# A change to a kernel

A Trainium2 kernel in raw Bass. Each change is traced through the code before it is run; then its result is given, and at the end why.

## The inputs

From the reference program:

~~~python
D_MODEL = 2048
BATCH = 1
SEQ = 256
DEPTH = 2
CHUNK = 64
RET_WIDTH = D_MODEL // 2
RET_HEADS = 4
RET_HEAD_DIM = RET_WIDTH // RET_HEADS
ROPE_BASE = 10000.0
RET_GN_EPS = 1e-5
RWKV_WIDTH = D_MODEL - RET_WIDTH
RWKV_HEAD_DIM = 64
RWKV_HEADS = RWKV_WIDTH // RWKV_HEAD_DIM
RWKV_LN_EPS = 64e-5
DECAY_RANK = _rwkv_lora_rank(1.8, 0.5)
ICLR_RANK = _rwkv_lora_rank(1.8, 0.5)
VRES_RANK = _rwkv_lora_rank(1.3, 0.5)
GATE_RANK = _rwkv_lora_rank(0.6, 0.8)
RET_IN = 4 * RET_WIDTH
RWKV_IN = 3 * RWKV_WIDTH + DECAY_RANK + ICLR_RANK + GATE_RANK
EVEN_IN = RET_IN + RWKV_IN
LRU_WIDTH = D_MODEL
LRU_BLOCK = 256
LRU_BLOCKS = LRU_WIDTH // LRU_BLOCK
CONV_WIDTH = 4
LRU_C = 8.0
D_FF = 4 * D_MODEL
NORM_EPS = 1e-6
N_EVEN = (DEPTH + 1) // 2
N_ODD = DEPTH // 2
kernel_name = 'hybrid_retention_rwkv7_rglru_trunk'
~~~

The reference program's inputs, by name, type and shape:

~~~text
x: float32 [1, 256, 2048]
ev_norm: float32 [1, 2048]
ev_w_in: float32 [1, 2048, 7456]
ev_w_out: float32 [1, 2048, 2048]
rw_mu: float32 [1, 3360]
rw_w0: float32 [1, 1024]
rw_w2: float32 [1, 64, 1024]
rw_a0: float32 [1, 1024]
rw_a2: float32 [1, 64, 1024]
rw_g2: float32 [1, 160, 1024]
rw_k_k: float32 [1, 1024]
rw_k_a: float32 [1, 1024]
rw_r_k: float32 [1, 16, 64]
rw_lnx_w: float32 [1, 1024]
rw_lnx_b: float32 [1, 1024]
rw_v0: float32 [0, 1024]
rw_v1: float32 [0, 1024, 32]
rw_v2: float32 [0, 32, 1024]
od_norm: float32 [1, 2048]
od_w_in: float32 [1, 2048, 4096]
od_conv_w: float32 [1, 4, 2048]
od_conv_b: float32 [1, 2048]
od_gx_w: float32 [1, 8, 256, 256]
od_gx_b: float32 [1, 2048]
od_ga_w: float32 [1, 8, 256, 256]
od_ga_b: float32 [1, 2048]
od_lam: float32 [1, 2048]
od_w_out: float32 [1, 2048, 2048]
ff_norm: float32 [2, 2048]
ff_w1: float32 [2, 2048, 8192]
ff_w2: float32 [2, 8192, 2048]
final_norm: float32 [2048]
~~~

## The kernel

This version passes the check below. Parts that the changes do not touch are left out, as marked.

~~~python
from contextlib import ExitStack
import concourse.bass as bass
from concourse import mybir
ALU = mybir.AluOpType
ACT = mybir.ActivationFunctionType
AX_X = mybir.AxisListType.X
F32 = mybir.dt.float32
F32R = mybir.dt.float32r
P = 128
T = 256
HALVES = T // P
D = 2048
KT = D // P
WIDE = 512
# ... lines 15 to 17 left out
CHUNK = 64
NCHUNK = T // CHUNK
RET_W = 1024
RET_HEADS = 4
RW_BLOCKS = 8
LEVELS = 6
# ... lines 24 to 30 left out
RW_EPS = 64e-5
DECAY_C = 0.6065306597126334
# ... lines 33 to 40 left out
CIDENT, CONES, CLEVEL, CSTRICT, CINCL, CSEG = 0, 128, 256, 256 + 128 * LEVELS, 384 + 128 * LEVELS, 448 + 128 * LEVELS
NCONST = CSEG + 256
def trunk(nc, x_in, params, consts, cossin, rdecay, ev_w_in, ev_w_out, rw_w2, rw_a2, rw_g2, od_w_in, gx_w, ga_w,
          od_w_out, ff_w1, ff_w2, final_norm, out):
    ctx = ExitStack()
    with ctx:
        def sb(name, shape, dt=F32, scope=ctx):
            return scope.enter_context(nc.sbuf_tensor(name, shape, dt))
        sems = {}
        def sem(name):
            if name not in sems:
                sems[name] = ctx.enter_context(nc.semaphore(name))
            return sems[name]
# ... lines 54 to 76 left out
        con = lasting("con", [P, NCONST])
# ... lines 78 to 80 left out
        stg = lasting("stg", [P, 2, HALVES, WIDE])
# ... lines 82 to 88 left out
        hidB_hi, hidB_lo = (at_b(n, [P, KT // 2, T], F32R) for n in ("hidB_hi", "hidB_lo"))
# ... lines 90 to 92 left out
        rw = Region(early.at)
        lora_in = rw("lora_in", [P, 4, T])
        lora_w = rw("lora_w", [P, 3, P])
        half_bias = rw("half_bias", [P, 2, RW_BLOCKS])
        def diagonal(name):
            return rw(name, [P, NCHUNK, P])
        v_bd, beta_bd, key_bd, kappa_bd = (diagonal(n) for n in ("v_bd", "beta_bd", "key_bd", "kappa_bd"))
        v_tok, key_tok, beta_tok = (diagonal(n) for n in ("v_tok", "key_tok", "beta_tok"))
        level_a, inv_t, seen_v = (diagonal(n) for n in ("level_a", "inv_t", "seen_v"))
        seen_y = rw("seen_y", [P, 2, NCHUNK, CHUNK])
# ... lines 103 to 108 stand in the diff
        table_d = rt("table_d", [P, 2, HALVES, T])
        table_cs = rt("table_cs", [P, HALVES, 2, P])
        rot_q, rot_k = (rt(n, [P, 4, HALVES, P]) for n in ("rot_q", "rot_k"))
# ... lines 112 to 122 left out
        acc = [ctx.enter_context(nc.psum_tensor(f"acc{i}", [P, WIDE], F32)) for i in range(4)]
        tp = [ctx.enter_context(nc.psum_tensor(f"tp{i}", [P, WIDE], F32)) for i in range(4)]
        def pcol(name, k):
            return par[:, COLS[name][0] + k:COLS[name][0] + k + 1]
        def xT(kt):
# ... lines 128 to 132 left out
        hi_ready, lo_ready, unit_used = sem("hi_ready"), sem("lo_ready"), sem("unit_used")
        t_done = [sem("t_done0"), sem("t_done1")]
        x_landed, x_updated, ssq_done = sem("x_landed"), sem("x_updated"), sem("ssq_done")
        stg_written, squared, t_hi, lhs_ready, z_ready = (sem("stg_written"), sem("squared"), sem("t_hi"),
# ... lines 137 to 145 left out
        def split_hi(act, n, j, wide=WIDE):
            act.wait_ge(raw_landed[j % RING], 16 * (2 * n + j // RING + 1))
            wait_count(act, unit_used, 8 * n + j - RING + 1)
            act.activation(w_hi[:, j % RING, :, 0:wide], raw[:, j % RING, :, 0:wide], ACT.Copy).then_inc(hi_ready, 1)
        def split_lo(dve, n, j, wide=WIDE):
            dve.wait_ge(hi_ready, 8 * n + j + 1)
            dve.tensor_tensor(w_lo[:, j % RING, :, 0:wide], raw[:, j % RING, :, 0:wide],
                              w_hi[:, j % RING, :, 0:wide], ALU.subtract).then_inc(lo_ready, 1)
        def multiply_part(pe, n, part, lhs, bank, wide=WIDE):
            j, kt, h = part // 4, part // 2, part % 2
            if part % 4 == 0:
                pe.wait_ge(lo_ready, 8 * n + j + 1)
            hi, lo = lhs(kt)
            o, tok = acc[2 * bank + h][:, 0:wide], slice(h * P, (h + 1) * P)
            wh, wl = w_hi[:, j % RING, kt % KU, 0:wide], w_lo[:, j % RING, kt % KU, 0:wide]
            nc.tensor.matmul(o, hi[:, tok], wh, start=(kt == 0), stop=False)
            nc.tensor.matmul(o, hi[:, tok], wl, start=False, stop=False)
            last = nc.tensor.matmul(o, lo[:, tok], wh, start=False, stop=(kt == KT - 1))
            if part % 4 == 3:
                last.then_inc(unit_used, 1)
# ... lines 166 to 294 left out
        def dve_finish_norm(dve, g):
            if g["post"] == "x" and g["col"] == 3 * WIDE and g.get("summed", True):
                dve.wait_ge(std_ready, g["norm"])
                dve.reciprocal(rstd[:, :], rstd[:, :]).then_inc(rstd_ready, 1)
# ... lines 299 to 325 left out
        def residual(c, k, gain, q=0, last=True):
            return dict(n=c["n"] + k, bank=k % 2, post="x", col=k * WIDE, transposed=last and gain is not None, gain=gain,
                        summed=last, wide=WIDE, tused=c["tused"][k % 2] + k // 2, xu=c["xu"] + k, xs=c["xs"] + k,
                        thi=c["thi"] + 4 * k, lhs=c["lhs"] + 4 * k, tp=(lhs_ready, c["lhs"] + 4 * max(k - 1, 0)),
                        norm=c["norm"] + 1)
        def mlp_group(c, q, g, gain):
            n, lhs0 = c["n"] + 8 * q, c["lhs"] + 8 * q
            if g < 4:
                free = (x_updated, c["xu"] + 4 * (q - 1) + g + 3) if g < 2 else (stg_written, 2 * (c["stg"] + 4 * q + g - 1))
                return dict(n=n + g, bank=g % 2, post="square", g=g, wide=WIDE, free=free, need=(c["lhs"] - 4, c["lhs"]),
                            tused=c["tused"][g % 2] + 2 * q + g // 2, stg=c["stg"] + 4 * q + g, hid=c["hid"] + 4 * q + g,
                            thi=c["thi"] + 8 * q + 2 * g, lhs=lhs0 + 2 * g, tp=(lhs_ready, lhs0 + 2 * max(g - 1, 0)),
                            norm=c["norm"])
# ... lines 339 to 345 left out
        def mlp(role, eng, layer, c, prev, gain):
            w1, w2 = ff_w1[layer], ff_w2[layer]
            def part(q, g, prev):
# ... lines 349 to 357 left out
            for g in range(1, 8):
                part(QUARTERS - 1, g, mlp_group(c, QUARTERS - 1, g - 1, gain))
            return mlp_group(c, QUARTERS - 1, 7, gain)
        def after_mlp(c, gain):
            t = 4 if gain else 0
            return dict(n=c["n"] + 32, tused=[v + 8 + t // 2 for v in c["tused"]], stg=c["stg"] + 16, hid=c["hid"] + 16,
                        xu=c["xu"] + 16, xs=c["xs"] + 4, thi=c["thi"] + 32 + 4 * t, lhs=c["lhs"] + 32 + 4 * t,
                        norm=c["norm"] + 1)
# ... lines 366 to 374 stand in the diff
            return dve.tensor_copy(z_lora[0:32, 2, :], bank[0:32, 0:T])
        LORA = dict(n=0, bank=0, post="z", wide=LORA_W, free=None, need=(12, 16), tused=2, stg=0, norm=1,
# ... lines 377 to 393 left out
        RET_N, RET_STG = 7, 7
        def once(eng, name, count):
            eng.wait_ge(sem(name), count)
        class Own:
            def __init__(self, eng, name, it=0, per=0):
                self.eng, self.sem, self.base, self.per, self.k = eng, sem(name), it * per, per, 0
            def __call__(self, ins):
                self.k += 1
                ins.then_inc(self.sem, 1)
                self.eng.wait_ge(self.sem, self.base + self.k)
# ... lines 404 to 415 stand in the diff
        def rwkv_zero(dve):
            for t in (v_bd, beta_bd, key_bd, kappa_bd):
                dve.memset(t[:, :, :], 0.0).then_inc(sem("rw_zeroed"), 1)
            for t in (lora_in[64:128, 0, :], lora_in[0:64, 1, :], lora_in[32:64, 3, :], lora_in[64:128, 3, :],
# ... lines 420 to 432 stand in the diff
                dve.tensor_scalar(half_bias[:, i, :], par[:, c0:c0 + RW_BLOCKS], 0.5, None, ALU.mult)\
                   .then_inc(sem("half_bias_ready"), 1)
            once(dve, "z_ready", 14)
# ... lines 436 to 460 stand in the diff
                else:
# ... lines 462 to 507 stand in the diff
                              ALU.mult).then_inc(sem("seen_ready"), 1)
# ... lines 509 to 533 stand in the diff
                    dve.scalar_tensor_tensor(new, tp[0][:, 0:P], end, scaled[:, :], ALU.mult, ALU.add)\
# ... lines 535 to 653 stand in the diff
                mm(tp[2][:, c * P:(c + 1) * P], key_bd[:, c, :], kappa_bd[:, c, :])
                mm(tp[3][:, c * CHUNK:(c + 1) * CHUNK], beta_bd[:, c, :], rho)
                last = mm(tp[3][:, T + c * CHUNK:T + (c + 1) * CHUNK], key_bd[:, c, :], rho)
            last.then_inc(sem("products_done"), 1)
            pe.wait_ge(sem("tokens_ready"), 3 * p + 1)
# ... lines 659 to 683 stand in the diff
                for c in range(NCHUNK):
                    last = mm(tp[1][:, c * P:(c + 1) * P], key_bd[:, c, :], beta_bd[:, c, :])
                last.then_inc(sem("inv_t_done"), 1)
                if l < LEVELS - 1:
# ... lines 688 to 693 stand in the diff
                s, v = state[:, c % 2, :], v_tok[:, c, :]
                if c:
# ... lines 696 to 705 stand in the diff
                    mm(tp[0][:, 0:P], beta_tok[:, c, :], u_bd[:, :], first=False).then_inc(sem("state_done"), 1)
                y = tp[1][:, c * CHUNK:(c + 1) * CHUNK]
                if c:
                    mm(y, s, chunks(rho_t)[:, c, :], last=False)
# ... lines 710 to 745 stand in the diff
            return ret_tok[:, group, :, c0:c1] if half is None else ret_tok[:, group, half, c0:c1]
        def rotate(eng, kind, rot, name):
            cos, sin = table_cs[:, :, 0, :], table_cs[:, :, 1, :]
            products, done = sem(name + "_products"), sem(name + "_rotated")
            for h in range(RET_HEADS):
                t1, t2 = ret_view(kind, h, part=0), ret_view(kind, h, part=1)
                if h:
                    eng.wait_ge(done, 2 * h)
# ... lines 754 to 756 left out
                eng.tensor_tensor(t1, rot[:, 0, :, :], rot[:, 1, :, :], ALU.subtract).then_inc(done, 1)
                eng.tensor_tensor(t2, rot[:, 2, :, :], rot[:, 3, :, :], ALU.add).then_inc(done, 1)
        RET_DONE = 2 * (RET_STG + 8)
        def retention(role, eng):
# ... lines 761 to 772 left out
            elif role == "dve":
# ... lines 774 to 776 left out
                for s in range(RET_HEADS + 2):
# ... lines 778 to 785 left out
                    if 0 <= h < RET_HEADS:
# ... lines 787 to 792 left out
                        eng.tensor_scalar(rdev[:, :], rmean[:, :, 1], RET_EPS, None, ALU.add).then_inc(sem("ret_variance"), 1)
# ... lines 794 to 802 left out
                    if h >= 0:
                        once(eng, "ret_hi", h + 1)
                        eng.tensor_tensor(hidA_lo[:, 2 * h:2 * h + 2, :],
                                          tp[2 * (h % 2)][:, :].rearrange("p (c t) -> p c t", c=2),
                                          hidA_hi[:, 2 * h:2 * h + 2, :], ALU.subtract).then_inc(sem("ret_split"), 1)
# ... lines 808 to 873 left out
        def out_projection(role, eng, c, w, gain, free, tp_first, need, prev=None):
# ... lines 875 to 889 left out
        C_ODD = after_mlp(C_MLP0, "od_norm")
# ... lines 891 to 1085 left out
        block = ctx.enter_context(nc.Block())
# ... lines 1087 to 1133 left out
    cols = [np.eye(P), same]
# ... lines 1135 to 1150 left out
    decay = np.where(seen[None], np.exp(lg[:, None, None] * np.abs(n - m)[None]), 0.0) / 16.0
# ... lines 1152 to 1180 left out
~~~

## The check

Each version is built for the chip and then run in the instruction-level simulator with its race detector on. The run must end, and the outputs must be finite and agree with the reference within bounds. A version can fail by a data race, a semaphore race, a deadlock, NaN or inf, wrong values, a read of memory that it has not written, or a refusal by the build. The simulator fills memory that was never written with NaN and refuses most reads of bytes that still belong to an earlier tile.

## Change 1, to the kernel above

~~~diff
--- before.py
+++ after.py
@@ -103,6 +103,7 @@
         state = rw("state", [P, 2, P])
         scaled, rhs_u, u_bd = (rw(n, [P, P]) for n in ("scaled", "rhs_u", "u_bd"))
         decay = rw("decay", [P, NCHUNK, CHUNK + 1])
+        decay_end = rw("decay_end", [P, NCHUNK])
         extra = rw("extra", [P, 4, T])
         rt = Region(early.at)
         qT, kT = rt("qT", [P, 8, T]), rt("kT", [P, 8, T])
@@ -366,9 +367,9 @@
         z_lora = extra
         def tile(t, i):
             return t[:, i // 4, (i // 2) % 2, (i % 2) * T:(i % 2 + 1) * T]
-        k_t, r_t, v_t, kk_t, b_t, km_t, sq_t, nrm_t = (tile(stg, i) for i in range(8))
+        out_t, cen_t, csq_t, kk_t, b_t, km_t, sq_t, nrm_t = (tile(stg, i) for i in range(8))
         rho_t, em_t = junk[:, 0:T], junk[:, T:2 * T]
-        thw_t, sum_t, iclr_t, outg_t = (extra[:, i, :] for i in range(4))
+        thw_t, sum_t, iclr_t, bon_t = (extra[:, i, :] for i in range(4))
         def lora_move(dve, c, bank):
             if c == 0:
                 return dve.tensor_copy(z_lora[:, 0:2, :], bank[:, :].rearrange("p (c t) -> p c t", c=2))
@@ -404,12 +405,17 @@
             def end(self):
                 assert not self.per or self.k == self.per, self.k
         HEADS = ((slice(0, 64), slice(0, 64)), (slice(64, 128), slice(64, 128)))
+        R_BLOCK, K_BLOCK, V_BLOCK = 0, RW_BLOCKS, 2 * RW_BLOCKS
         def chunks(t):
             return t.rearrange("p (c t) -> p c t", c=NCHUNK)
+        def in_chunks(t):
+            return t.rearrange("p (c n) -> p c n", c=NCHUNK)
         def over_chunks(col, wide=P):
             return con[:, col:col + wide].rearrange("p (o n) -> p o n", o=1).broadcast_to((P, NCHUNK, wide))
         def pcol_at(name, p):
             return par[:, bass.ds(p + COLS[name][0], 1)]
+        def z_at(p, block):
+            return z[:, bass.ds(p + block, 1), :].rearrange("p o t -> p (o t)")
         def mix_difference(dve, own, dst, src, rows=P):
             dve.tensor_tensor(dst[0:rows, 1:T], src[0:rows, 0:T - 1], src[0:rows, 1:T], ALU.subtract).then_inc(own, 1)
             dve.tensor_scalar(dst[0:rows, 0:1], src[0:rows, 0:1], -1.0, None, ALU.mult).then_inc(own, 1)
@@ -420,13 +426,14 @@
                       lora_w[32:64, 2, :], lora_w[64:128, 2, :]):
                 dve.memset(t, 0.0).then_inc(sem("rw_zeroed"), 1)
             dve.memset(decay[:, :, 0:1], 1.0).then_inc(sem("rw_zeroed"), 1)
-        def load_lora(pool, p):
-            landed = sem("lora_landed")
+        def load_front_lora(pool, p):
             cols = bass.ds(p * P, P)
-            pool.dma_start(lora_w[0:64, 0, :], rw_w2[:, cols]).then_inc(landed, 16)
-            pool.dma_start(lora_w[64:128, 0, :], rw_a2[:, cols]).then_inc(landed, 16)
-            pool.dma_start(lora_w[:, 1, :], rw_g2[0:P, cols]).then_inc(landed, 16)
-            pool.dma_start(lora_w[0:32, 2, :], rw_g2[P:P + 32, cols]).then_inc(landed, 16)
+            pool.dma_start(lora_w[0:64, 0, :], rw_w2[:, cols]).then_inc(sem("front_lora_landed"), 16)
+            pool.dma_start(lora_w[64:128, 0, :], rw_a2[:, cols]).then_inc(sem("front_lora_landed"), 16)
+        def load_gate_lora(pool, p):
+            cols = bass.ds(p * P, P)
+            pool.dma_start(lora_w[:, 1, :], rw_g2[0:P, cols]).then_inc(sem("gate_lora_landed"), 16)
+            pool.dma_start(lora_w[0:32, 2, :], rw_g2[P:P + 32, cols]).then_inc(sem("gate_lora_landed"), 16)
         def rwkv_prepare_dve(dve):
             for i, name in enumerate(("w0", "a0")):
                 c0 = COLS[name][0]
@@ -436,25 +443,142 @@
             rows = (P, P, 32)
             for i, (dst, n) in enumerate(zip((kk_t, b_t, km_t), rows)):
                 mix_difference(dve, sem("lora_difference"), dst, z_lora[:, i, :], n)
-            for i, (dst, dif, n) in enumerate(zip((k_t, r_t, v_t), (kk_t, b_t, km_t), rows)):
+            for i, (dst, dif, n) in enumerate(zip((out_t, cen_t, csq_t), (kk_t, b_t, km_t), rows)):
                 once(dve, "lora_difference", 2 * i + 2)
                 mu = par[0:n, COLS["mu"][0] + 24 + i:COLS["mu"][0] + 25 + i]
                 dve.scalar_tensor_tensor(dst[0:n], dif[0:n], mu, z_lora[0:n, i, :], ALU.mult, ALU.add)\
                    .then_inc(sem("lora_mixed"), 1)
-            once(dve, "lora_inputs", 4)
         def rwkv_prepare_act(act):
             once(act, "rw_zeroed", 11)
             once(act, "lora_mixed", 3)
             done = sem("lora_inputs")
-            act.activation(lora_in[0:64, 0, :], k_t[0:64], ACT.Tanh).then_inc(done, 1)
-            act.activation(lora_in[64:128, 1, :], k_t[64:128], ACT.Copy).then_inc(done, 1)
-            act.activation(lora_in[:, 2, :], r_t, ACT.Sigmoid).then_inc(done, 1)
-            act.activation(lora_in[0:32, 3, :], v_t[0:32], ACT.Sigmoid).then_inc(done, 1)
+            act.activation(lora_in[0:64, 0, :], out_t[0:64], ACT.Tanh).then_inc(done, 1)
+            act.activation(lora_in[64:128, 1, :], out_t[64:128], ACT.Copy).then_inc(done, 1)
+            act.activation(lora_in[:, 2, :], cen_t, ACT.Sigmoid).then_inc(done, 1)
+            act.activation(lora_in[0:32, 3, :], csq_t[0:32], ACT.Sigmoid).then_inc(done, 1)
             once(act, "half_bias_ready", 2)
-        def rwkv_pool(pool, p, load):
-            if load:
-                pool.wait_ge(sem("lora_done"), p + 1)
-                load_lora(pool, p + 1)
+        def dve_front_mix(dve, q):
+            if not isinstance(q, int) or q:
+                dve.wait_ge(sem("kappa_ready"), 7 * q)
+                dve.wait_ge(sem("bonus_in"), q)
+            else:
+                once(dve, "lora_mixed", 3)
+            dif = sem("difference")
+            for t, block in ((kk_t, K_BLOCK), (b_t, R_BLOCK), (km_t, V_BLOCK)):
+                mix_difference(dve, dif, t, z_at(q, block))
+            for i, (t, block) in enumerate(((kk_t, K_BLOCK), (b_t, R_BLOCK), (km_t, V_BLOCK))):
+                dve.wait_ge(dif, 6 * q + 2 * i + 2)
+                dve.scalar_tensor_tensor(z_at(q, block), t, pcol_at("mu", q + block), z_at(q, block), ALU.mult, ALU.add)\
+                   .then_inc(sem("mixed"), 1)
+        def dve_front_decay(dve, own, q):
+            dve.wait_ge(sem("tanh_ready"), 2 * q + 1)
+            own(dve.tensor_scalar(thw_t, thw_t, 1.0, None, ALU.add))
+            dve.tensor_tensor_scan(sum_t, con[:, CSEG:CSEG + T], thw_t, 0.0, ALU.mult, ALU.add)\
+               .then_inc(sem("log_decay_ready"), 1)
+            dve.wait_ge(sem("tanh_ready"), 2 * q + 2)
+            own(dve.tensor_scalar(iclr_t, iclr_t, 0.5, 0.5, ALU.mult, ALU.add))
+            dve.wait_ge(sem("mixed"), 3 * q + 3)
+            own(dve.tensor_scalar(km_t, iclr_t, -1.0, pcol_at("k_a", q), ALU.add, ALU.mult))
+            own(dve.scalar_tensor_tensor(km_t, km_t, 1.0, z_at(q, K_BLOCK), ALU.add, ALU.mult))
+        def dve_front_sum(dve, q):
+            dve.wait_ge(sem("kk_sum_done"), q + 1)
+            dve.tensor_scalar(nrm_t, acc[0][:, 0:T], 1e-24, None, ALU.max).then_inc(sem("kk_sum_read"), 1)
+        def dve_front_kk(dve, own, q):
+            dve.wait_ge(sem("kk_root_ready"), q + 1)
+            own(dve.reciprocal(nrm_t, nrm_t))
+            own(dve.scalar_tensor_tensor(kk_t, z_at(q, K_BLOCK), pcol_at("k_k", q), nrm_t, ALU.mult, ALU.mult))
+            own(dve.tensor_tensor(b_t, kk_t, iclr_t, ALU.mult))
+            own.end()
+        def dve_front_keys(dve, q):
+            dve.wait_ge(sem("decay_ready"), 2 * q + 2)
+            for a, b in HEADS:
+                dve.tensor_tensor(beta_bd[a, :, b], chunks(b_t[a]), chunks(em_t[a]), ALU.mult).then_inc(sem("kappa_ready"), 1)
+            for a, b in HEADS:
+                dve.tensor_tensor(key_bd[a, :, b], chunks(km_t[a]), chunks(em_t[a]), ALU.mult).then_inc(sem("kappa_ready"), 1)
+            dve.scalar_tensor_tensor(sq_t, z_at(q, R_BLOCK), pcol_at("r_k", q), km_t, ALU.mult, ALU.mult)\
+               .then_inc(sem("bonus_in"), 1)
+        def dve_front_kappa(dve, q):
+            for a, b in HEADS:
+                dve.tensor_tensor(kappa_bd[a, :, b], chunks(kk_t[a]), decay[a, :, 0:CHUNK], ALU.mult).then_inc(sem("kappa_ready"), 1)
+        def dve_front_rho(dve, q):
+            dve.tensor_tensor(chunks(rho_t), chunks(z_at(q, R_BLOCK)), decay[:, :, 1:CHUNK + 1], ALU.mult)\
+               .then_inc(sem("kappa_ready"), 1)
+        def act_front_square(act, q):
+            act.wait_ge(sem("mixed"), 3 * q + 3)
+            act.activation(b_t, z_at(q, K_BLOCK), ACT.Square, scale=pcol_at("k_k", q)).then_inc(sem("kk_square"), 1)
+        def act_front_tanh(act, q):
+            act.wait_ge(sem("lora_done"), q + 1)
+            act.activation(thw_t, acc[1][:, 0:T], ACT.Tanh, scale=0.5,
+                           bias=half_bias[:, 0, bass.ds(q, 1)]).then_inc(sem("tanh_ready"), 1)
+            act.activation(iclr_t, acc[1][:, T:2 * T], ACT.Tanh, scale=0.5,
+                           bias=half_bias[:, 1, bass.ds(q, 1)]).then_inc(sem("tanh_ready"), 1)
+        def act_front_exp(act, q):
+            act.wait_ge(sem("log_decay_ready"), q + 1)
+            act.activation(decay[:, :, 1:CHUNK + 1], chunks(sum_t), ACT.Exp, scale=-DECAY_C / 2).then_inc(sem("decay_ready"), 1)
+            act.activation(em_t, sum_t, ACT.Exp, scale=DECAY_C / 2).then_inc(sem("decay_ready"), 1)
+        def act_front_root(act, q):
+            act.wait_ge(sem("kk_sum_read"), q + 1)
+            act.activation(nrm_t, nrm_t, ACT.Sqrt).then_inc(sem("kk_root_ready"), 1)
+        def act_front_v(act, q):
+            for a, b in HEADS:
+                act.activation(v_bd[a, :, b], chunks(z_at(q, V_BLOCK)[a]), ACT.Copy).then_inc(sem("v_ready"), 1)
+        def mm(out, lhsT, rhs, first=True, last=True):
+            return nc.tensor.matmul(out, lhsT, rhs, start=first, stop=last)
+        ones = con[:, CONES:CONES + P]
+        def pe_front_lora(pe, q):
+            pe.wait_ge(sem("front_lora_landed"), 32 * (q + 1))
+            if not isinstance(q, int) or q:
+                pe.wait_ge(sem("tanh_ready"), 2 * q)
+            mm(acc[1][:, 0:T], lora_w[:, 0, :], lora_in[:, 0, :])
+            mm(acc[1][:, T:2 * T], lora_w[:, 0, :], lora_in[:, 1, :]).then_inc(sem("lora_done"), 1)
+        def pe_front_sum(pe, q):
+            if not isinstance(q, int) or q > 1:
+                pe.wait_ge(sem("gated"), q - 1)
+            pe.wait_ge(sem("kk_square"), q + 1)
+            mm(acc[0][:, 0:T], ones, b_t).then_inc(sem("kk_sum_done"), 1)
+        def pe_mean(pe, n):
+            pe.wait_ge(sem("bonus_ready"), n + 1)
+            pe.wait_ge(sem("out_copied"), n + 1)
+            mm(acc[0][:, 0:T], ones, out_t).then_inc(sem("mean_done"), 1)
+        def pe_variance(pe, n):
+            pe.wait_ge(sem("gate_lora_landed"), 32 * (n + 1))
+            pe.wait_ge(sem("centred_square"), n + 1)
+            mm(acc[0][:, 0:T], ones, csq_t)
+            mm(acc[0][:, T:2 * T], lora_w[:, 1, :], lora_in[:, 2, :], last=False)
+            mm(acc[0][:, T:2 * T], lora_w[:, 2, :], lora_in[:, 3, :], first=False).then_inc(sem("variance_done"), 1)
+        def dve_centre(dve, n):
+            if not isinstance(n, int) or n:
+                dve.wait_ge(sem("rw_split"), n)
+            dve.wait_ge(sem("mean_done"), n + 1)
+            dve.scalar_tensor_tensor(cen_t, acc[0][:, 0:T], -1.0 / CHUNK, out_t, ALU.mult, ALU.add).then_inc(sem("centred"), 1)
+        def act_centre_square(act, n):
+            act.wait_ge(sem("centred"), n + 1)
+            act.activation(csq_t, cen_t, ACT.Square).then_inc(sem("centred_square"), 1)
+        def dve_variance(dve, n):
+            dve.wait_ge(sem("variance_done"), n + 1)
+            dve.tensor_scalar(csq_t, acc[0][:, 0:T], 1.0 / CHUNK, RW_EPS, ALU.mult, ALU.add).then_inc(sem("variance_ready"), 1)
+        def act_deviation(act, n):
+            act.wait_ge(sem("variance_ready"), n + 1)
+            act.activation(csq_t, csq_t, ACT.Sqrt).then_inc(sem("deviation_ready"), 1)
+        def dve_gate(dve, n):
+            own = Own(dve, "norm_own", n, 4)
+            dve.wait_ge(sem("deviation_ready"), n + 1)
+            own(dve.reciprocal(csq_t, csq_t))
+            own(dve.tensor_tensor(cen_t, cen_t, csq_t, ALU.mult))
+            own(dve.tensor_scalar(cen_t, cen_t, pcol_at("lnx_w", n), pcol_at("lnx_b", n), ALU.mult, ALU.add))
+            dve.wait_ge(sem("bonus_ready"), n + 1)
+            own(dve.tensor_tensor(cen_t, cen_t, bon_t, ALU.add))
+            dve.tensor_tensor(cen_t, cen_t, acc[0][:, T:2 * T], ALU.mult).then_inc(sem("gated"), 1)
+            own.end()
+        def act_result_hi(act, n):
+            act.wait_ge(sem("gated"), n + 1)
+            act.activation(hidB_hi[:, bass.ds(n, 1), :].rearrange("p o t -> p (o t)"), cen_t, ACT.Copy).then_inc(sem("rw_hi"), 1)
+        def dve_result_lo(dve, n):
+            dve.wait_ge(sem("rw_hi"), n + 1)
+            dve.tensor_tensor(hidB_lo[:, bass.ds(n, 1), :].rearrange("p o t -> p (o t)"), cen_t,
+                              hidB_hi[:, bass.ds(n, 1), :].rearrange("p o t -> p (o t)"), ALU.subtract)\
+               .then_inc(sem("rw_split"), 1)
+        def rwkv_pool(pool, p, gate, front):
             for l in range(1, LEVELS):
                 if l == 1:
                     pool.wait_ge(sem("inv_start"), p + 1)
@@ -462,46 +586,25 @@
                     pool.wait_ge(sem("y_done"), 5 * p + l - 1)
                 pool.tensor_tensor(level_a[:, :, :], v_bd[:, :, :], over_chunks(CLEVEL + l * P), ALU.mult)\
                     .then_inc(sem("level_ready"), 1)
-        def rwkv_dve(dve, p):
-            n = RET_N + p
-            own = Own(dve, "dve_own", p, 13)
-            split_lo(dve, n, 0)
-            dif = sem("difference")
-            for i, (dst, blk) in enumerate(((kk_t, 8), (b_t, 0), (km_t, 16))):
-                mix_difference(dve, dif, dst, z[:, bass.ds(p + blk, 1), :].rearrange("p o t -> p (o t)"))
-            for i, (dst, d, blk) in enumerate(((k_t, kk_t, 8), (r_t, b_t, 0), (v_t, km_t, 16))):
-                dve.wait_ge(dif, 6 * p + 2 * i + 2)
-                dve.scalar_tensor_tensor(dst, d, pcol_at("mu", p + blk), z[:, bass.ds(p + blk, 1), :]
-                                         .rearrange("p o t -> p (o t)"), ALU.mult, ALU.add).then_inc(sem("mixed"), 1)
-            split_lo(dve, n, 1)
-            dve.wait_ge(sem("kk_sum_done"), p + 1)
-            dve.tensor_scalar(nrm_t, tp[0][:, 0:T], 1e-24, None, ALU.max).then_inc(sem("kk_sum_read"), 1)
-            dve.wait_ge(sem("tanh_ready"), 2 * p + 1)
-            own(dve.tensor_scalar(thw_t, thw_t, 1.0, None, ALU.add))
-            dve.tensor_tensor_scan(sum_t, con[:, CSEG:CSEG + T], thw_t, 0.0, ALU.mult, ALU.add)\
-               .then_inc(sem("log_decay_ready"), 1)
-            dve.wait_ge(sem("tanh_ready"), 2 * p + 2)
-            own(dve.tensor_scalar(iclr_t, iclr_t, 0.5, 0.5, ALU.mult, ALU.add))
-            own(dve.tensor_scalar(km_t, iclr_t, -1.0, pcol_at("k_a", p), ALU.add, ALU.mult))
-            own(dve.scalar_tensor_tensor(km_t, km_t, 1.0, k_t, ALU.add, ALU.mult))
-            dve.wait_ge(sem("kk_root_ready"), p + 1)
-            own(dve.reciprocal(nrm_t, nrm_t))
-            own(dve.scalar_tensor_tensor(kk_t, k_t, pcol_at("k_k", p), nrm_t, ALU.mult, ALU.mult))
-            own(dve.tensor_tensor(b_t, kk_t, iclr_t, ALU.mult))
-            split_lo(dve, n, 2)
-            dve.wait_ge(sem("decay_ready"), 2 * p + 2)
-            for a, b in HEADS:
-                dve.tensor_tensor(kappa_bd[a, :, b], chunks(kk_t[a]), decay[a, :, 0:CHUNK], ALU.mult).then_inc(sem("kappa_ready"), 1)
-            dve.tensor_tensor(chunks(rho_t), chunks(r_t), decay[:, :, 1:CHUNK + 1], ALU.mult).then_inc(sem("kappa_ready"), 1)
-            for a, b in HEADS:
-                dve.tensor_tensor(beta_bd[a, :, b], chunks(b_t[a]), chunks(em_t[a]), ALU.mult).then_inc(sem("kappa_ready"), 1)
-            for a, b in HEADS:
-                dve.tensor_tensor(key_bd[a, :, b], chunks(km_t[a]), chunks(em_t[a]), ALU.mult).then_inc(sem("kappa_ready"), 1)
-            dve.scalar_tensor_tensor(sq_t, r_t, pcol_at("r_k", p), km_t, ALU.mult, ALU.mult).then_inc(sem("bonus_in"), 1)
-            split_lo(dve, n, 3)
+                if l == 2 and gate:
+                    pool.wait_ge(sem("variance_done"), p)
+                    load_gate_lora(pool, p)
+                if l == 4 and front:
+                    pool.wait_ge(sem("lora_done"), p + 2)
+                    load_front_lora(pool, p + 2)
+        def rwkv_dve(dve, p, norm, front):
+            g, q = RET_N + p, p + 1
+            own = Own(dve, "dve_own", p, 4)
+            front_own = Own(dve, "front_own", q, 7)
+            if norm:
+                dve_centre(dve, p - 1)
+                dve.wait_ge(sem("state_ready"), 3 * p)
+            own(dve.tensor_copy(decay_end[:, :], decay[:, :, CHUNK]))
+            if front:
+                dve_front_mix(dve, q)
             dve.wait_ge(sem("products_done"), p + 1)
-            dve.tensor_tensor(seen_v[:, :, :], tp[2][:, :].rearrange("p (c n) -> p c n", c=NCHUNK), over_chunks(CSTRICT),
-                              ALU.mult).then_inc(sem("seen_ready"), 1)
+            dve.tensor_tensor(seen_v[:, :, :], in_chunks(tp[2][:, :]), over_chunks(CSTRICT), ALU.mult)\
+               .then_inc(sem("seen_ready"), 1)
             dve.scalar_tensor_tensor(seen_y[:, 0, :, :], chunks(tp[3][:, 0:T]), -1.0, over_chunks(CINCL, CHUNK),
                                      ALU.mult, ALU.mult).then_inc(sem("seen_ready"), 1)
             dve.tensor_tensor(seen_y[:, 1, :, :], chunks(tp[3][:, T:2 * T]), over_chunks(CINCL, CHUNK),
@@ -509,25 +612,42 @@
             dve.wait_ge(sem("a_copied"), p + 1)
             own(dve.tensor_tensor(level_a[:, :, :], v_bd[:, :, :], over_chunks(CLEVEL), ALU.mult))
             dve.wait_ge(sem("tokens_done"), 3 * p + 2)
-            own(dve.tensor_tensor(key_bd[:, :, :], over_chunks(CIDENT), level_a[:, :, :], ALU.subtract))
-            dve.sem_inc(sem("inv_start"), 1)
-            split_lo(dve, n, 4)
+            dve.tensor_tensor(key_bd[:, :, :], over_chunks(CIDENT), level_a[:, :, :], ALU.subtract).then_inc(sem("inv_start"), 1)
+            split_lo(dve, g, 2)
+            if norm:
+                dve_variance(dve, p - 1)
             for l in range(1, LEVELS):
                 dve.wait_ge(sem("y_done"), 5 * p + l)
                 if l == 1:
                     dve.wait_ge(sem("tokens_done"), 3 * p + 3)
-                dve.tensor_tensor(beta_bd[:, :, :], over_chunks(CIDENT), tp[2][:, :].rearrange("p (c n) -> p c n", c=NCHUNK),
-                                  ALU.subtract).then_inc(sem("w_ready"), 1)
+                dve.tensor_tensor(beta_bd[:, :, :], over_chunks(CIDENT), in_chunks(tp[2][:, :]), ALU.subtract)\
+                   .then_inc(sem("w_ready"), 1)
                 if l < LEVELS - 1:
                     dve.wait_ge(sem("inv_done"), 4 * p + l)
-                    dve.tensor_copy(key_bd[:, :, :], tp[0][:, :].rearrange("p (c n) -> p c n", c=NCHUNK))\
-                       .then_inc(sem("inv_ready"), 1)
+                    dve.tensor_copy(key_bd[:, :, :], in_chunks(tp[0][:, :])).then_inc(sem("inv_ready"), 1)
+                if l == 1:
+                    if norm:
+                        dve_gate(dve, p - 1)
                 if l == 2:
-                    split_lo(dve, n, 5)
-            split_lo(dve, n, 6)
+                    split_lo(dve, g, 3)
+                    if front:
+                        dve_front_decay(dve, front_own, q)
+                if l == 3:
+                    if norm:
+                        dve_result_lo(dve, p - 1)
+                    if front:
+                        dve_front_sum(dve, q)
+                    split_lo(dve, g, 4)
+                if l == 4:
+                    if front:
+                        dve_front_kk(dve, front_own, q)
+            split_lo(dve, g, 5)
             for c in range(NCHUNK - 1):
+                if c == 0:
+                    dve.wait_ge(sem("bonus_done"), p + 1)
+                    dve.tensor_tensor(bon_t, acc[0][:, 0:T], z_at(p, V_BLOCK), ALU.mult).then_inc(sem("bonus_ready"), 1)
                 dve.wait_ge(sem("state_done"), 3 * p + c + 1)
-                new, end = state[:, (c + 1) % 2, :], decay[:, c, CHUNK:CHUNK + 1]
+                new, end = state[:, (c + 1) % 2, :], decay_end[:, c:c + 1]
                 if c == 0:
                     dve.tensor_scalar(new, tp[0][:, 0:P], end, None, ALU.mult).then_inc(sem("state_ready"), 1)
                 else:
@@ -535,119 +655,88 @@
                        .then_inc(sem("state_ready"), 1)
                 if c < NCHUNK - 2:
                     dve.wait_ge(sem("state_ready"), 3 * p + c + 1)
-                    own(dve.tensor_scalar(scaled[:, :], new, decay[:, c + 1, CHUNK:CHUNK + 1], None, ALU.mult))
-                if c == 1:
-                    split_lo(dve, n, 7)
-            dve.wait_ge(sem("mean_done"), p + 1)
-            dve.scalar_tensor_tensor(b_t, tp[2][:, 0:T], -1.0 / CHUNK, kk_t, ALU.mult, ALU.add).then_inc(sem("centred"), 1)
-            dve.wait_ge(sem("bonus_done"), p + 1)
-            dve.tensor_tensor(km_t, tp[0][:, 0:T], v_t, ALU.mult).then_inc(sem("bonus_ready"), 1)
-            dve.wait_ge(sem("variance_done"), p + 1)
-            dve.tensor_scalar(nrm_t, tp[3][:, 0:T], 1.0 / CHUNK, RW_EPS, ALU.mult, ALU.add).then_inc(sem("variance_ready"), 1)
-            dve.wait_ge(sem("deviation_ready"), p + 1)
-            own(dve.reciprocal(nrm_t, nrm_t))
-            own(dve.tensor_tensor(b_t, b_t, nrm_t, ALU.mult))
-            dve.tensor_scalar(b_t, b_t, pcol_at("lnx_w", p), pcol_at("lnx_b", p), ALU.mult, ALU.add).then_inc(sem("normed"), 1)
-            dve.wait_ge(sem("normed"), 2 * p + 1)
-            dve.wait_ge(sem("bonus_ready"), p + 1)
-            dve.tensor_tensor(b_t, b_t, km_t, ALU.add).then_inc(sem("normed"), 1)
-            dve.wait_ge(sem("normed"), 2 * p + 2)
-            dve.tensor_tensor(b_t, b_t, outg_t, ALU.mult).then_inc(sem("gated"), 1)
-            dve.wait_ge(sem("rw_hi"), p + 1)
-            dve.tensor_tensor(hidB_lo[:, bass.ds(p, 1), :].rearrange("p o t -> p (o t)"), b_t,
-                              hidB_hi[:, bass.ds(p, 1), :].rearrange("p o t -> p (o t)"), ALU.subtract)\
-               .then_inc(sem("rw_split"), 1)
-            dve.wait_ge(sem("rw_split"), p + 1)
+                    own(dve.tensor_scalar(scaled[:, :], new, decay_end[:, c + 1:c + 2], None, ALU.mult))
+                    split_lo(dve, g, 6 + c)
+            if front:
+                dve.wait_ge(sem("inv_t_done"), LEVELS * (p + 1))
+                dve_front_keys(dve, q)
+                split_lo(dve, g + 1, 0)
+                dve.wait_ge(sem("rhs_done"), NCHUNK * (p + 1))
+                dve_front_kappa(dve, q)
+                dve.wait_ge(sem("out_done"), p + 1)
+                dve_front_rho(dve, q)
+                split_lo(dve, g + 1, 1)
             own.end()
-        def rwkv_act(act, p):
-            n = RET_N + p
-            split_hi(act, n, 0)
-            split_hi(act, n, 1)
-            act.wait_ge(sem("mixed"), 3 * p + 1)
-            act.activation(sq_t, k_t, ACT.Square, scale=pcol_at("k_k", p)).then_inc(sem("kk_square"), 1)
-            act.wait_ge(sem("mixed"), 3 * p + 3)
-            for a, b in HEADS:
-                act.activation(v_bd[a, :, b], chunks(v_t[a]), ACT.Copy).then_inc(sem("v_ready"), 1)
-            act.wait_ge(sem("kk_sum_read"), p + 1)
-            act.activation(nrm_t, nrm_t, ACT.Sqrt).then_inc(sem("kk_root_ready"), 1)
-            act.wait_ge(sem("lora_done"), p + 1)
-            act.activation(thw_t, tp[1][:, 0:T], ACT.Tanh, scale=0.5,
-                           bias=half_bias[:, 0, bass.ds(p, 1)]).then_inc(sem("tanh_ready"), 1)
-            act.activation(iclr_t, tp[2][:, 0:T], ACT.Tanh, scale=0.5,
-                           bias=half_bias[:, 1, bass.ds(p, 1)]).then_inc(sem("tanh_ready"), 1)
-            act.activation(outg_t, tp[3][:, 0:T], ACT.Copy).then_inc(sem("gate_ready"), 1)
-            split_hi(act, n, 2)
+        def rwkv_act(act, p, norm, front):
+            g, q = RET_N + p, p + 1
             act.wait_ge(sem("tokens_done"), 3 * p + 1)
-            act.activation(v_tok[:, :, :], tp[0][:, :].rearrange("p (c n) -> p c n", c=NCHUNK), ACT.Copy)\
-               .then_inc(sem("tokens_ready"), 1)
-            act.wait_ge(sem("log_decay_ready"), p + 1)
-            act.activation(decay[:, :, 1:CHUNK + 1], chunks(sum_t), ACT.Exp, scale=-DECAY_C / 2).then_inc(sem("decay_ready"), 1)
-            act.activation(em_t, sum_t, ACT.Exp, scale=DECAY_C / 2).then_inc(sem("decay_ready"), 1)
-            split_hi(act, n, 3)
+            act.activation(v_tok[:, :, :], in_chunks(tp[0][:, :]), ACT.Copy).then_inc(sem("tokens_ready"), 1)
+            if norm:
+                act_centre_square(act, p - 1)
+            split_hi(act, g, 2)
             act.wait_ge(sem("products_done"), p + 1)
-            act.activation(v_bd[:, :, :], tp[1][:, :].rearrange("p (c n) -> p c n", c=NCHUNK), ACT.Copy)\
-               .then_inc(sem("a_copied"), 1)
+            act.activation(v_bd[:, :, :], in_chunks(tp[1][:, :]), ACT.Copy).then_inc(sem("a_copied"), 1)
             act.wait_ge(sem("tokens_done"), 3 * p + 2)
-            act.activation(key_tok[:, :, :], tp[0][:, :].rearrange("p (c n) -> p c n", c=NCHUNK), ACT.Copy)\
-               .then_inc(sem("tokens_ready"), 1)
+            act.activation(key_tok[:, :, :], in_chunks(tp[0][:, :]), ACT.Copy).then_inc(sem("tokens_ready"), 1)
+            if front:
+                act_front_square(act, q)
             act.wait_ge(sem("tokens_done"), 3 * p + 3)
-            act.activation(beta_tok[:, :, :], tp[3][:, :].rearrange("p (c n) -> p c n", c=NCHUNK), ACT.Copy, scale=-1.0)\
-               .then_inc(sem("tokens_ready"), 1)
-            split_hi(act, n, 4)
+            act.activation(beta_tok[:, :, :], in_chunks(tp[3][:, :]), ACT.Copy, scale=-1.0).then_inc(sem("tokens_ready"), 1)
             for l in range(LEVELS):
                 act.wait_ge(sem("inv_t_done"), LEVELS * p + l + 1)
-                act.activation(inv_t[:, :, :], tp[1][:, :].rearrange("p (c n) -> p c n", c=NCHUNK), ACT.Copy)\
-                   .then_inc(sem("inv_t_ready"), 1)
+                act.activation(inv_t[:, :, :], in_chunks(tp[1][:, :]), ACT.Copy).then_inc(sem("inv_t_ready"), 1)
+                if l == 0:
+                    split_hi(act, g, 3)
+                    if norm:
+                        act_deviation(act, p - 1)
+                if l == 1:
+                    if front:
+                        act_front_tanh(act, q)
                 if l == 2:
-                    split_hi(act, n, 5)
-            split_hi(act, n, 6)
+                    if norm:
+                        act_result_hi(act, p - 1)
+                    split_hi(act, g, 4)
+                if l == 3:
+                    if front:
+                        act_front_exp(act, q)
+                        act_front_root(act, q)
+                if l == 4:
+                    split_hi(act, g, 5)
+            if front:
+                act.wait_ge(sem("level_ready"), 5 * (p + 1))
+                act_front_v(act, q)
             for c in range(NCHUNK):
                 act.wait_ge(sem("rhs_done"), NCHUNK * p + c + 1)
                 act.activation(rhs_u[:, :], tp[2][:, 0:P], ACT.Copy).then_inc(sem("rhs_ready"), 1)
                 act.wait_ge(sem("u_done"), NCHUNK * p + c + 1)
                 act.activation(u_bd[:, :], tp[3][:, 0:P], ACT.Copy).then_inc(sem("u_ready"), 1)
-                if c == 1:
-                    split_hi(act, n, 7)
+                if c < 2:
+                    split_hi(act, g, 6 + c)
+                elif c == 2 and front:
+                    split_hi(act, g + 1, 0)
             act.wait_ge(sem("out_done"), p + 1)
-            act.activation(kk_t, tp[1][:, 0:T], ACT.Copy).then_inc(sem("out_copied"), 1)
-            act.wait_ge(sem("centred"), p + 1)
-            act.activation(em_t, b_t, ACT.Square).then_inc(sem("centred_square"), 1)
-            act.wait_ge(sem("variance_ready"), p + 1)
-            act.activation(nrm_t, nrm_t, ACT.Sqrt).then_inc(sem("deviation_ready"), 1)
-            act.wait_ge(sem("gated"), p + 1)
-            act.activation(hidB_hi[:, bass.ds(p, 1), :].rearrange("p o t -> p (o t)"), b_t, ACT.Copy).then_inc(sem("rw_hi"), 1)
-            act.wait_ge(unit_used, 8 * (n + 1))
+            act.activation(out_t, tp[1][:, 0:T], ACT.Copy).then_inc(sem("out_copied"), 1)
+            act.wait_ge(unit_used, 8 * (g + 1))
             for h in range(HALVES):
                 act.activation(ret_tok[:, bass.ds(p, 1), h, :].rearrange("p o n -> p (o n)"), acc[2 + h][:, :], ACT.Copy,
                                scale=rstd[:, h:h + 1]).then_inc(stg_written, 1)
-        def rwkv_pe(pe, p):
-            n = RET_N + p
-            done_parts = [0]
-            def more(m):
-                for part in range(done_parts[0], done_parts[0] + m):
-                    multiply_part(pe, n, part, xT, 1)
-                done_parts[0] += m
-            def mm(out, lhsT, rhs, first=True, last=True):
-                return nc.tensor.matmul(out, lhsT, rhs, start=first, stop=last)
-            ones = con[:, CONES:CONES + P]
-            pe.wait_ge(stg_written, 2 * (RET_STG + p))
-            more(2)
-            pe.wait_ge(sem("kk_square"), p + 1)
-            mm(tp[0][:, 0:T], ones, sq_t).then_inc(sem("kk_sum_done"), 1)
-            pe.wait_ge(sem("lora_landed"), 64 * (p + 1))
-            mm(tp[1][:, 0:T], lora_w[:, 0, :], lora_in[:, 0, :])
-            mm(tp[2][:, 0:T], lora_w[:, 0, :], lora_in[:, 1, :])
-            mm(tp[3][:, 0:T], lora_w[:, 1, :], lora_in[:, 2, :], last=False)
-            mm(tp[3][:, 0:T], lora_w[:, 2, :], lora_in[:, 3, :], first=False).then_inc(sem("lora_done"), 1)
-            more(2)
+            if front:
+                split_hi(act, g + 1, 1)
+        def more(pe, p, parts, m):
+            todo = range(parts[0], min(32, parts[0] + m))
+            for part in todo:
+                multiply_part(pe, RET_N + p, part, xT, 1)
+            parts[0] += len(todo)
+        def rwkv_pe(pe, p, norm, front, parts):
             pe.wait_ge(sem("v_ready"), 2 * p + 2)
-            pe.wait_ge(sem("kk_sum_read"), p + 1)
             for c in range(NCHUNK):
                 last = nc.tensor.transpose(tp[0][:, c * P:(c + 1) * P], v_bd[:, c, :], ident)
             last.then_inc(sem("tokens_done"), 1)
-            more(3)
+            if norm:
+                pe_mean(pe, p - 1)
+            pe.wait_ge(stg_written, 2 * (RET_STG + p))
+            more(pe, p, parts, 3)
             pe.wait_ge(sem("kappa_ready"), 7 * p + 7)
-            pe.wait_ge(sem("gate_ready"), p + 1)
             for c in range(NCHUNK):
                 rho = chunks(rho_t)[:, c, :]
                 mm(tp[1][:, c * P:(c + 1) * P], kappa_bd[:, c, :], beta_bd[:, c, :])
@@ -659,25 +748,29 @@
             for c in range(NCHUNK):
                 last = nc.tensor.transpose(tp[0][:, c * P:(c + 1) * P], key_bd[:, c, :], ident)
             last.then_inc(sem("tokens_done"), 1)
-            more(2)
+            if norm:
+                pe_variance(pe, p - 1)
+            more(pe, p, parts, 2)
             pe.wait_ge(sem("seen_ready"), 3 * p + 3)
             for c in range(NCHUNK):
                 last = nc.tensor.transpose(tp[3][:, c * P:(c + 1) * P], beta_bd[:, c, :], ident)
             last.then_inc(sem("tokens_done"), 1)
-            more(1)
+            more(pe, p, parts, 2)
             pe.wait_ge(sem("inv_start"), p + 1)
             for c in range(NCHUNK):
                 last = nc.tensor.transpose(tp[1][:, c * P:(c + 1) * P], key_bd[:, c, :], ident)
             last.then_inc(sem("inv_t_done"), 1)
+            if front:
+                pe_front_lora(pe, p + 1)
             pe.wait_ge(sem("tokens_ready"), 3 * p + 2)
             for l in range(1, LEVELS):
-                more(1)
+                more(pe, p, parts, 1)
                 pe.wait_ge(sem("level_ready"), 5 * p + l)
                 pe.wait_ge(sem("inv_t_ready"), LEVELS * p + l)
                 for c in range(NCHUNK):
                     last = mm(tp[2][:, c * P:(c + 1) * P], level_a[:, c, :], inv_t[:, c, :])
                 last.then_inc(sem("y_done"), 1)
-                more(1)
+                more(pe, p, parts, 2)
                 pe.wait_ge(sem("w_ready"), 5 * p + l)
                 if l > 1:
                     pe.wait_ge(sem("inv_ready"), 4 * p + l - 1)
@@ -688,6 +781,8 @@
                     for c in range(NCHUNK):
                         last = mm(tp[0][:, c * P:(c + 1) * P], beta_bd[:, c, :], key_bd[:, c, :])
                     last.then_inc(sem("inv_done"), 1)
+                if l == 2 and front:
+                    pe_front_sum(pe, p + 1)
             pe.wait_ge(sem("tokens_ready"), 3 * p + 3)
             pe.wait_ge(sem("inv_t_ready"), LEVELS * (p + 1))
             for c in range(NCHUNK):
@@ -696,10 +791,16 @@
                     pe.wait_ge(sem("state_ready"), 3 * p + c)
                     mm(tp[2][:, 0:P], kappa_bd[:, c, :], s, last=False)
                 mm(tp[2][:, 0:P], seen_v[:, c, :], v, first=(c == 0)).then_inc(sem("rhs_done"), 1)
-                more(1)
+                if c == 0:
+                    if front:
+                        pe.wait_ge(sem("kk_sum_read"), p + 2)
+                    else:
+                        pe.wait_ge(sem("gated"), p)
+                    mm(acc[0][:, 0:T], ones, sq_t).then_inc(sem("bonus_done"), 1)
+                more(pe, p, parts, 1)
                 pe.wait_ge(sem("rhs_ready"), NCHUNK * p + c + 1)
                 mm(tp[3][:, 0:P], inv_t[:, c, :], rhs_u[:, :]).then_inc(sem("u_done"), 1)
-                more(1)
+                more(pe, p, parts, 1)
                 pe.wait_ge(sem("u_ready"), NCHUNK * p + c + 1)
                 if c < NCHUNK - 1:
                     mm(tp[0][:, 0:P], key_tok[:, c, :], v, last=False)
@@ -710,36 +811,74 @@
                 mm(y, v, seen_y[:, 1, c, :], first=(c == 0), last=False)
                 last = mm(y, u_bd[:, :], seen_y[:, 0, c, :], first=False)
             last.then_inc(sem("out_done"), 1)
-            mm(tp[0][:, 0:T], ones, sq_t).then_inc(sem("bonus_done"), 1)
-            more(2)
-            pe.wait_ge(sem("out_copied"), p + 1)
-            mm(tp[2][:, 0:T], ones, kk_t).then_inc(sem("mean_done"), 1)
-            more(32 - done_parts[0])
-            pe.wait_ge(sem("centred_square"), p + 1)
-            mm(tp[3][:, 0:T], ones, em_t).then_inc(sem("variance_done"), 1)
+            more(pe, p, parts, 32)
         def rwkv(role, eng):
+            LAST = RW_BLOCKS - 1
             if role == "sp":
                 with eng.Fori(0, RW_BLOCKS) as p:
                     for j in range(UNITS):
                         load_unit(eng, RET_N + p, j, ev_w_in, 0, p * WIDE)
             elif role == "pool":
                 once(eng, "rw_zeroed", 11)
-                load_lora(eng, 0)
-                with eng.Fori(0, RW_BLOCKS - 1) as p:
-                    rwkv_pool(eng, p, True)
-                rwkv_pool(eng, RW_BLOCKS - 1, False)
+                load_front_lora(eng, 0)
+                load_gate_lora(eng, 0)
+                once(eng, "lora_done", 1)
+                load_front_lora(eng, 1)
+                rwkv_pool(eng, 0, False, True)
+                with eng.Fori(1, LAST - 1) as p:
+                    rwkv_pool(eng, p, True, True)
+                for p in (LAST - 1, LAST):
+                    rwkv_pool(eng, p, True, False)
             elif role == "dve":
                 rwkv_prepare_dve(eng)
-                with eng.Fori(0, RW_BLOCKS) as p:
-                    rwkv_dve(eng, p)
+                dve_front_mix(eng, 0)
+                own = Own(eng, "front_own", 0, 7)
+                dve_front_sum(eng, 0)
+                for j in range(2):
+                    split_lo(eng, RET_N, j)
+                dve_front_decay(eng, own, 0)
+                dve_front_kk(eng, own, 0)
+                dve_front_keys(eng, 0)
+                dve_front_kappa(eng, 0)
+                dve_front_rho(eng, 0)
+                rwkv_dve(eng, 0, False, True)
+                with eng.Fori(1, LAST) as p:
+                    rwkv_dve(eng, p, True, True)
+                rwkv_dve(eng, LAST, True, False)
+                dve_centre(eng, LAST)
+                dve_variance(eng, LAST)
+                dve_gate(eng, LAST)
+                dve_result_lo(eng, LAST)
             elif role == "act":
+                for j in range(2):
+                    split_hi(eng, RET_N, j)
                 rwkv_prepare_act(eng)
-                with eng.Fori(0, RW_BLOCKS) as p:
-                    rwkv_act(eng, p)
+                act_front_square(eng, 0)
+                act_front_v(eng, 0)
+                act_front_tanh(eng, 0)
+                act_front_exp(eng, 0)
+                act_front_root(eng, 0)
+                rwkv_act(eng, 0, False, True)
+                with eng.Fori(1, LAST) as p:
+                    rwkv_act(eng, p, True, True)
+                rwkv_act(eng, LAST, True, False)
+                act_centre_square(eng, LAST)
+                act_deviation(eng, LAST)
+                act_result_hi(eng, LAST)
             elif role == "pe":
+                parts = [0]
+                eng.wait_ge(stg_written, 2 * RET_STG)
+                more(eng, 0, parts, 4)
                 eng.wait_ge(sem("lora_inputs"), 4)
-                with eng.Fori(0, RW_BLOCKS) as p:
-                    rwkv_pe(eng, p)
+                pe_front_sum(eng, 0)
+                pe_front_lora(eng, 0)
+                more(eng, 0, parts, 4)
+                rwkv_pe(eng, 0, False, True, parts)
+                with eng.Fori(1, LAST) as p:
+                    rwkv_pe(eng, p, True, True, [0])
+                rwkv_pe(eng, LAST, True, False, [0])
+                pe_mean(eng, LAST)
+                pe_variance(eng, LAST)
         def ret_view(kind, h, half=None, part=None):
             group, c0 = 2 * kind + h // 2, (h % 2) * 2 * P + (part or 0) * P
             c1 = c0 + (2 * P if part is None else P)
~~~

### Trace

1. The hunks, in order.
- Regions: adds `decay_end` [P, 4] (16 bytes per partition) before `extra`.
- Names: `stg` tiles 0 to 2 become `out_t, cen_t, csq_t`; `extra` slot 3 becomes `bon_t`.
- Helpers: `in_chunks`, `z_at`, and block numbers 0, 8, 16.
- LoRA loads: split into `front_lora_landed` and `gate_lora_landed`, 32 per block each.
- Preparation: mixed LoRA rows go to the renamed tiles; DVE's wait on `lora_inputs` goes.
- New front functions (mix in place in `z`, decay, kk sum in acc[0], LoRA in acc[1]) and norm functions (mean, variance and gate in acc[0]).
- `rwkv_pool`, `rwkv_dve`, `rwkv_act`, `rwkv_pe`: block p now also runs the front of p+1 and the norm of p-1, and the `split_hi`, `split_lo` and `more` calls move.
- `rwkv`: a peeled prologue, block 0, a loop over 1..6, block 7 and an epilogue.

2. `decay_end`. It is written by `own(dve.tensor_copy(decay_end[:, :], decay[:, :, CHUNK]))` and read later by DVE, with `own` waiting in between. The growth is small. For p >= 1 the copy follows `dve.wait_ge(sem("state_ready"), 3 * p)`, so the previous block's updates that read it are complete. This closes.

3. The `Own` counts. `rwkv_dve` has the copy, `level_a`, and `scaled` for c = 0 and 1: 4, matching `Own(dve, "dve_own", p, 4)`. The front has 4 in decay (thw, iclr, km twice) and 3 in kk: 7, matching `front_own`. `dve_gate` makes 4 counted calls, and its final multiply increments `gated` instead. All close.

4. Preparation, q = 0. DVE mixes the LoRA rows to `lora_mixed` = 3. ACT reads `out_t, cen_t, csq_t` after that. `dve_front_mix(0)` waits `lora_mixed` 3 before rewriting `kk_t, b_t, km_t`. The in-place mixes wait for `difference` 2, 4 and 6, so the shifted reads are finished before `z` is overwritten. `act_front_square(0)` overwrites `b_t` only after `mixed` 3. The removed DVE wait on `lora_inputs` protected tiles 0 to 2, which DVE now next writes in `dve_centre` (tile 1), in block 1. PE waits for `lora_inputs` 4 before feeding that chain. No early race is seen here.

5. LoRA loads. Pool issues two front DMAs and two gate DMAs after `rw_zeroed` 11. PE waits the full 32 for the front pair, and block 1's front pair is issued only after `lora_done` 1. The Trainium skill's page on DMA says only the full increment shows that the data landed, and 32 for two DMAs with no third in flight is full. This closes.

6. The PE prologue. The code is `eng.wait_ge(stg_written, 2 * RET_STG)`, then `more(eng, 0, parts, 4)`, then the `lora_inputs` wait, then `pe_front_sum(eng, 0)`. With RET_N = 7, `more` runs `multiply_part(pe, 7, part, xT, 1)` for parts 0..3. Part 0 satisfies `part % 4 == 0`, so `pe.wait_ge(lo_ready, 8 * n + j + 1)` is a wait for 57. Who brings `lo_ready` to 57?

7. The producers of `lo_ready`. `split_lo(dve, n, j)` gives one increment after `hi_ready` 8n+j+1. Groups 0..6 give 56. The removed code made the 57th with `split_lo(dve, n, 0)` at the top of `rwkv_dve`, at n = 7. The new code makes it in the DVE prologue with `for j in range(2): split_lo(eng, RET_N, j)`. That loop stands after `dve_front_sum(eng, 0)`. `rwkv_prepare_dve` and `dve_front_mix` contain no split.

8. What does DVE meet before that loop? `dve_front_sum(0)` begins with `dve.wait_ge(sem("kk_sum_done"), q + 1)`, so it needs 1. The only increment is in `pe_front_sum`: `mm(acc[0][:, 0:T], ones, b_t).then_inc(sem("kk_sum_done"), 1)`. PE reaches that line only after `more(eng, 0, parts, 4)`. PE therefore waits for `lo_ready` 57 from DVE, while DVE waits for `kk_sum_done` 1 from PE.

9. Can another engine break the circle? ACT runs `split_hi(7, 0)` and `split_hi(7, 1)` first, which brings `hi_ready` to 58, and later supplies `kk_square` 1. Neither increments `lo_ready` or `kk_sum_done`. Each engine has one instruction stream, and a wait in it holds what is behind it. ACT then stops at `act_front_tanh`, waiting for `lora_done` 1, and Pool waits for the same count. Nothing moves.

10. Could a surplus in `lo_ready` satisfy 57 early? The passing code used 8n+j+1 on both sides, and `multiply_part` reads `w_lo` behind that wait, so a surplus would have let PE read unsplit weights. Eight splits per group give exactly 56 before this point.

11. A second look at block 0, supposing the first circle were absent. After the two prologue calls `parts` is 8. In `rwkv_pe(0)`, `more(pe, p, parts, 3)` takes parts 8..10. Part 8 has j = 2 and waits for `lo_ready` 59. DVE issues `split_lo(dve, g, 2)` only after `dve.wait_ge(sem("products_done"), p + 1)`, and PE increments `products_done` only after that `more`. This is a second circle, independent of the first.

12. A middle block, p = 3, starts with parts 0. Calls of 3, 2 and 2 reach part 6, within units 0 and 1, whose splits came in block 2. At l = 1 the calls of 1 and 2 take parts 7, 8 and 9. Part 8 needs `split_lo(g, 2)`, which follows `inv_start` on DVE and needs nothing later from PE. The second circle is confined to p = 0. The whole plan gives 7 + 15 + 8 = 30 parts, and `more(pe, p, parts, 32)` takes the last 2.

13. The last block, p = 7, without a front: PE waits `gated` >= 7 before the bonus sum, and `dve_gate(6)` raises it to 7 at l = 1 on DVE. This closes.

14. Weighing. The `lo_ready` 57 against `kk_sum_done` 1 circle is certain on every schedule and is met before block 0's body. The printed accesses ahead of it (the mixes, LoRA inputs and loads) are ordered. The part 8 circle stands behind it. The forecast is a hang in the RWKV prologue, between PE and DVE.

Verdict before the run: it deadlocks (chance of passing: 3 in 100).

### Result

The version deadlocked.

~~~text
DeadlockException: Deadlock detected!
simulate(): machine quiescent with 43 timeline(s) still parked — deadlock:
  core 0 I-15560: parked on SemWait { wait: SyncWait { sync_type: semaphore, id: 105, ant_name: Some("lo_ready"), wait_mode: sem_ge_reg, wait_value: None, wait_reg: Some("SP_tmp_347") }, receive_overhead_ns: 0 }
  core 0 I-2063: parked on SemWait { wait: SyncWait { sync_type: semaphore, id: 133, ant_name: Some("lora_done"), wait_mode: sem_ge_imm, wait_value: Some(1), wait_reg: None }, receive_overhead_ns: 8 }
  core 0 I-2595: parked on SemWait { wait: SyncWait { sync_type: semaphore, id: 133, ant_name: Some("lora_done"), wait_mode: sem_ge_imm, wait_value: Some(1), wait_reg: None }, receive_overhead_ns: 8 }
  core 0 I-5401: parked on SemWait { wait: SyncWait { sync_type: semaphore, id: 194, ant_name: Some("kk_sum_done"), wait_mode: sem_ge_imm, wait_value: Some(1), wait_reg: None }, receive_overhead_ns: 7 }
[cut]
~~~

## Trying a fix

Steps 6 to 8 hold: I-5401 parks on kk_sum_done 1, two others on lora_done 1; the register wait on lo_ready is likely SP's, and the message is cut. Step 11's part 8 circle needs mending, and part 12 at l = 2 waits for split 3, behind inv_done 2.

~~~diff
--- before.py
+++ after.py
@@ -724,5 +724,6 @@
                 split_hi(act, g + 1, 1)
         def more(pe, p, parts, m):
-            todo = range(parts[0], min(32, parts[0] + m))
+            parts[1] += m
+            todo = range(parts[0], min(32, parts[1]))
             for part in todo:
                 multiply_part(pe, RET_N + p, part, xT, 1)
@@ -756,5 +757,5 @@
                 last = nc.tensor.transpose(tp[3][:, c * P:(c + 1) * P], beta_bd[:, c, :], ident)
             last.then_inc(sem("tokens_done"), 1)
-            more(pe, p, parts, 2)
+            more(pe, p, parts, 1)
             pe.wait_ge(sem("inv_start"), p + 1)
             for c in range(NCHUNK):
@@ -834,7 +835,7 @@
                 dve_front_mix(eng, 0)
                 own = Own(eng, "front_own", 0, 7)
-                dve_front_sum(eng, 0)
                 for j in range(2):
                     split_lo(eng, RET_N, j)
+                dve_front_sum(eng, 0)
                 dve_front_decay(eng, own, 0)
                 dve_front_kk(eng, own, 0)
@@ -867,5 +868,5 @@
                 act_result_hi(eng, LAST)
             elif role == "pe":
-                parts = [0]
+                parts = [0, 0]
                 eng.wait_ge(stg_written, 2 * RET_STG)
                 more(eng, 0, parts, 4)
@@ -874,8 +875,9 @@
                 pe_front_lora(eng, 0)
                 more(eng, 0, parts, 4)
+                parts[1] = 0
                 rwkv_pe(eng, 0, False, True, parts)
                 with eng.Fori(1, LAST) as p:
-                    rwkv_pe(eng, p, True, True, [0])
-                rwkv_pe(eng, LAST, True, False, [0])
+                    rwkv_pe(eng, p, True, True, [0, 0])
+                rwkv_pe(eng, LAST, True, False, [0, 0])
                 pe_mean(eng, LAST)
                 pe_variance(eng, LAST)
~~~

The splits now need only ACT's early split_hi. The planned count lets block 0 skip its eight finished parts, so part 8 comes at l = 1. One part fewer before inv_start gives 12 parts by the second call of l = 2, all in units 0 to 2; later units follow their splits, and more(32) takes the last three. The remaining risk is a race in the new overlap or a wait in left-out lines. Chance of passing: 77 in 100.

The patched version passed the check.

The run confirms that the build and simulator check passes with all the hunks together; none was tried alone, and the patched version was not run on a chip. The patch cures the circles, not only the check. In blocks 1 to 7 it gives up one part before `inv_start`, so `more(pe, p, parts, 32)` takes three instead of two. In block 0 the first calls multiply nothing, and the last call takes three where the unpatched count would have left it none. The eight prologue parts stay. The reading of the `lo_ready` wait as SP's rests on left-out lines.

## Why change 1 failed

A wait cannot be met by an increment that lies behind it, directly or through another engine's wait. The rule comes from the code, where each engine runs one stream in order. Before the change `split_lo(dve, n, 0)` stood at the top of `rwkv_dve`, ahead of the wait for `kk_sum_done`, and splits 0 to 3 stood ahead of the wait for `products_done`.

The other two circles follow from the same rule, though no run showed them alone. In block 0, part 8 came before `products_done`, while its split came after. In the blocks that start with part 0, twelve parts, 0 to 11, may precede the `inv_done` of l = 2, because unit 3's split follows DVE's wait for it. The calls 3, 2, 2, then 1 and 2 twice, made thirteen.

A chip would hang too; the Trainium skill's page on hangs lists unsatisfiable semaphore waits as a cause.

The trace in hindsight. The forecast was right and so was the cause. Steps 6 to 8 decided it, and step 9's stop of ACT and Pool matches the two `lora_done` waits. PE's own wait for `lo_ready` 57 is not among the printed lines of the message; it follows from the printed code.

Step 12 is false in "The second circle is confined to p = 0" if taken as clearing middle blocks. Its check of parts against splits stopped at part 9; at l = 2 the calls take 10, then 11 and 12. Part 12 needs `lo_ready` 8n+4, and PE gives the `inv_done` 4p+2 that DVE awaits first only after part 12. So each middle block holds a circle of its own, and so does the last.

The patched version has none of the three circles. The split calls of groups 0 to 6 stand in left-out lines, so the 56 is inferred from the printed formula 8n+j+1 and from the earlier version's passing; the other deciding lines are printed.

To carry over. When multiply parts are spread among waits of another engine's chain, number every part that opens a unit, in the prologue, block 0 and a middle block to the end, and check that its splits, on ACT and on DVE, stand ahead of any wait that PE satisfies, directly or through another engine, only after that part.
